# A change to a kernel

A Trainium2 kernel in Tile. Each change is traced through the code before it is run; then its result is given, and at the end why.

## The inputs

From the reference program:

~~~python
D_MODEL = 2048
BATCH = 1
SEQ = 256
DEPTH = 1
CHUNK = 64
N_MIXERS = 2
N_RWKV = (DEPTH + N_MIXERS - 1) // N_MIXERS
N_MAMBA = DEPTH // N_MIXERS
RWKV_HEAD = 64
RWKV_HEADS = D_MODEL // RWKV_HEAD
LORA_DECAY = 96
LORA_ICLR = 96
LORA_VALUE = 64
LORA_GATE = 256
GN_EPS = 64e-5
SSM_INNER = 2 * D_MODEL
SSM_HEAD = 64
SSM_HEADS = SSM_INNER // SSM_HEAD
SSM_GROUPS = 8
SSM_HPG = SSM_HEADS // SSM_GROUPS
SSM_STATE = 128
SSM_CONV = 4
SSM_BC = SSM_GROUPS * SSM_STATE
SSM_CONV_DIM = SSM_INNER + 2 * SSM_BC
SSM_PROJ = SSM_INNER + SSM_CONV_DIM + SSM_HEADS
FFN_HIDDEN = 5504
FFN_CONV = 3
RMS_EPS = 1e-6
N_MOD = 6
PLE_DIM = 256
ATTN_WIDTH = D_MODEL // 2
CONV_WIDTH = D_MODEL - ATTN_WIDTH
HEAD_DIM = 64
N_Q_HEADS = ATTN_WIDTH // HEAD_DIM
N_KV_HEADS = 4
GQA_GROUP = N_Q_HEADS // N_KV_HEADS
KV_WIDTH = N_KV_HEADS * HEAD_DIM
WINDOW = 128
BLOCK = 128
ROT_DIM = HEAD_DIM // 4
ROPE_THETA = 500000.0
CONV_K = 3
CONV_GROUPS = 16
EPS = 1e-6
NEG_INF = -1e30
def setup_inputs(seed=0):
    out = dict(first_inputs(seed))
    for name, value in second_inputs(seed + 1).items():
        if name != "x":
            out[name + "_2"] = value
    return out
def setup_inputs(seed=0):
    import zlib
    import numpy as np
    out = dict(_drawn_inputs(seed))
    spreads = {}
    factors = {'rwkv_w1': 4.282,
     'rwkv_w2': 4.278,
     'rwkv_a0': 3.441,
     'rwkv_ln_b': 8.0,
     'ffn_conv_b': 8.0,
     'norm_gain_2': 4.23,
     'q_norm_gain_2': 200.0,
     'k_norm_gain_2': 200.0,
     'attn_sinks_2': 64.0,
     'ple_gate_norm_gain_2': 198.5,
     'b_ple_gate_2': 200.0,
     'ple_norm_gain_2': 200.0,
     'w_ple_gate_2': 2.954}
    for name, (base, spread) in spreads.items():
        noise = np.random.default_rng([zlib.crc32(name.encode()), seed]).standard_normal(out[name].shape)
        drawn = base * np.exp(spread * noise) if base else spread * noise
        out[name] = jnp.asarray(drawn.astype(out[name].dtype))
    for name, factor in factors.items():
        out[name] = (out[name] * factor).astype(out[name].dtype)
    return out
~~~

## The kernel

This version passes the check below. Parts that the changes do not touch are left out, as marked.

~~~python
import numpy as np
from contextlib import ExitStack
from itertools import chain
import concourse.bass as bass
import concourse.tile as tile
from concourse import mybir
F32 = mybir.dt.float32
F32R = mybir.dt.float32r
AF = mybir.ActivationFunctionType
ALU = mybir.AluOpType
AX = mybir.AxisListType
PSUM = bass.MemoryType.PSUM
DRAM = bass.MemoryType.DRAM
P = 128
T = 256
D = 2048
KT = 16
NPAIR = 16
NFF = 43
RMS_EPS = 1e-6
GN_EPS = 64e-5
C1 = -0.5 * float(np.exp(-0.5))
IDN, ONE, BON, CEN, GMK, SEL, SMK = 0, 128, 256, 384, 512, 640, 672
NCST = 928
V_NPRE, V_MU, V_KK, V_KA, V_RK, V_LNW, V_LNB, V_W0, V_A0, V_NFP, V_NG2, V_PG2 = (
    0, 16, 112, 128, 144, 160, 176, 192, 208, 224, 240, 256)
V_ADAB, V_ADAT, V_CONV, V_CONV2 = 272, 368, 464, 808
V_NMP, V_NFPO = 832, 848
NVEC = 864
W2_ORDER = (8, 9, 10, 11, 12, 13, 14, 0, 1, 2, 3, 4, 5, 6, 15, 7)
D_KAH, D_KAC, D_W0H, D_A0H, D_AM, D_BM, D_AF, D_BF = 0, 16, 32, 48, 64, 80, 96, 112
def body(tc, A, out, tap=None):
    nc = tc.nc
    tap = tap or {}
    mark = tap.get("mark", lambda *a: None)
    top = ExitStack()
    V, S, G, PE, SP = nc.vector, nc.scalar, nc.gpsimd, nc.tensor, nc.sync
    mm = PE.matmul
    def pool(name, bufs=1, **kw):
        return tc.tile_pool(name=name, bufs=bufs, **kw)
# ... lines 41 to 44 left out
    hilo = top.enter_context(pool("hilo", 1))
    lora = ExitStack()
    lpool = lora.enter_context(pool("lora", 1))
# ... lines 48 to 50 left out
    drm = top.enter_context(pool("drm", 1, space=DRAM))
    PSB = {"g": 2, "m": 3, "s": 3}
    def ps(tag):
        return psp.tile([P, 512], F32, tag=tag, name="ps_" + tag, bufs=PSB[tag])
    def t_(pl, shape, tag, dt=F32, bufs=None):
        kw = {} if bufs is None else {"bufs": bufs}
        return pl.tile(shape, dt, tag=tag, name=tag, **kw)
    cst = t_(const, [P, NCST], "cst")
# ... lines 59 to 73 left out
    G.memset(epsr[:, 1:2], GN_EPS)
    def vcol(base, i):
        return vec[:, base + i:base + i + 1]
    dv = t_(const, [P, 128], "dv")
    def dcol(base, i):
        return dv[:, base + i:base + i + 1]
    V.tensor_scalar(dv[:, D_KAH:D_KAH + 16], vec[:, V_KA:V_KA + 16], 0.5, None, op0=ALU.mult)
    V.tensor_scalar(dv[:, D_KAC:D_KAC + 16], vec[:, V_KA:V_KA + 16], -0.5, 1.0, op0=ALU.mult, op1=ALU.add)
    V.tensor_scalar(dv[:, D_W0H:D_W0H + 32], vec[:, V_W0:V_W0 + 32], 0.5, None, op0=ALU.mult)
    cnt, share = [0], [3]
    def load(ap):
        raw = t_(rawp, [P, 2048], "raw")
        SP.dma_start(raw, ap)
        return raw
    def split(src):
        n = src.shape[-1]
        hi = t_(whl[0], [P, 1024], "whi", F32R)
        lo = t_(whl[0], [P, 1024], "wlo", F32R)
        S.activation(hi[:, :n], src, AF.Copy)
        cnt[0] += 1
        e = G if cnt[0] % share[0] == 0 else V
        e.tensor_sub(lo[:, :n], src, hi[:, :n])
        return hi, lo
    def fm_unit(ap, x, acc):
        raw = load(ap)
        xh, xl = x
        for hf in range(2):
            wh, wl = split(raw[:, hf * 1024:(hf + 1) * 1024])
            for k in range(8):
                kt = hf * 8 + k
                sl = slice(k * P, (k + 1) * P)
                mm(acc, wh[:, sl], xh[:, kt, :], start=(kt == 0), stop=False)
                mm(acc, wh[:, sl], xl[:, kt, :], start=False, stop=False)
                mm(acc, wl[:, sl], xh[:, kt, :], start=False, stop=(kt == KT - 1))
    def tm_units(ap, x, accs, blocks, lead=0):
        raw = None
        held = []
        def run(wts, bl, hf):
            wh, wl = wts
            for j, (key, kt, st, sp_) in enumerate(bl):
                a = accs(key)[hf]
                sl = slice(j * 512, (j + 1) * 512)
                xh, xl = x(kt, hf)
                mm(a, xh, wh[:, sl], start=st, stop=False)
                mm(a, xl, wh[:, sl], start=False, stop=False)
                mm(a, xh, wl[:, sl], start=False, stop=sp_)
        for i in range(0, len(blocks), 2):
            if i % 4 == 0:
                raw = load(ap[i // 4])
            o = (i % 4) * 512
            n = min(2, len(blocks) - i)
            wts = split(raw[:, o:o + n * 512])
            bl = blocks[i:i + n]
            run(wts, bl, 0)
            if i // 2 < lead:
                held.append((wts, bl))
                if i // 2 == lead - 1:
                    for w_, b_ in held:
                        run(w_, b_, 1)
            else:
                run(wts, bl, 1)
    def tm_accs():
        cur = {}
        def get(nb):
            if nb not in cur:
                tg = "g" if nb % 2 == 0 else "s"
                cur[nb] = [ps(tg), ps(tg)]
            return cur[nb]
        return get
    def halves(t):
        xh, xl = t
        return lambda kt, hf: (xh[:, kt, hf * P:(hf + 1) * P], xl[:, kt, hf * P:(hf + 1) * P])
    sil = t_(const, [P, KT], "sil")
    tmpc = t_(const, [P, KT], "tmpc")
    S.activation(tmpc, cT, AF.Tanh, scale=0.5)
    V.scalar_tensor_tensor(sil, tmpc, 1.0, cT, op0=ALU.add, op1=ALU.mult)
    V.tensor_scalar(sil, sil, 0.5, None, op0=ALU.mult)
    ada_pool = [1]
    def ada_group(seg, cg, accs):
        c0 = seg * D + cg * 512
        first = [True, True]
        for q in range(4):
            raw = load_ada(q, c0)
            for a in range(4):
                sc = sil[:, q * 4 + a:q * 4 + a + 1]
                w = 1 if a < ada_pool[0] else 0
                if accs[w] is None:
                    accs[w] = t_(accp, [P, 512], f"acc{w}", bufs=2 - w)
                acc = accs[w]
                if first[w]:
                    if w:
                        S.activation(acc, raw[:, a, :], AF.Copy, scale=sc)
                    else:
                        V.tensor_scalar(acc, raw[:, a, :], sc, None, op0=ALU.mult)
                elif w:
                    tp = t_(small, [P, 512], "nbr", bufs=1)
                    S.activation(tp, raw[:, a, :], AF.Copy, scale=sc)
                    G.tensor_tensor(acc, acc, tp, op=ALU.add)
                else:
                    V.scalar_tensor_tensor(acc, raw[:, a, :], sc, acc, op0=ALU.mult, op1=ALU.add)
                first[w] = False
            yield
    def load_ada(q, c0):
        raw = t_(rawp, [P, 2048], "raw").rearrange("p (a c) -> p a c", c=512)
        SP.dma_start(raw, A["ada_w"][q * 512:(q + 1) * 512, c0:c0 + 512].rearrange("(a p) c -> p a c", p=P))
        return raw
    def ada_fm(seg, cg, accs):
        p_ = ps("m")
        accs = [a for a in accs if a is not None]
        for i in range(4):
            for e, acc in enumerate(accs):
                mm(p_[:, i:i + 1], acc[:, i * P:(i + 1) * P], ones[:, 0:1], start=(e == 0), stop=(e == len(accs) - 1))
        r = t_(small, [P, 4], "adav")
        c = seg * 16 + cg * 4
        V.tensor_tensor(r, p_[:, 0:4], vec[:, V_ADAB + c:V_ADAB + c + 4], op=ALU.add)
        V.tensor_tensor(r, r, vec[:, V_ADAT + c:V_ADAT + c + 4], op=ALU.add)
        return r
    def ada_scale(seg, cg, base, nbase):
        accs = [None, None]
        yield from ada_group(seg, cg, accs)
        r = ada_fm(seg, cg, accs)
        V.scalar_tensor_tensor(dv[:, base + cg * 4:base + cg * 4 + 4], r, 1.0,
                               vec[:, nbase + cg * 4:nbase + cg * 4 + 4], op0=ALU.add, op1=ALU.mult)
    def ada_shift(seg, cg, base):
        accs = [None, None]
        yield from ada_group(seg, cg, accs)
        r = ada_fm(seg, cg, accs)
        V.tensor_copy(dv[:, base + cg * 4:base + cg * 4 + 4], r)
    def ada_row(seg, cg, nbase, dst):
        accs = [None, None]
        yield from ada_group(seg, cg, accs)
        r = ada_fm(seg, cg, accs)
        V.tensor_tensor(r, r, vec[:, nbase + cg * 4:nbase + cg * 4 + 4], op=ALU.mult)
        SP.dma_start(dst[0, cg * 512:(cg + 1) * 512].rearrange("(k p) -> p k", p=P), r)
    def rsqrt_cols(dst, src, scale, eps_col):
        S.activation(dst, src, AF.Sqrt, scale=scale, bias=epsr[:dst.shape[0], eps_col:eps_col + 1])
        V.reciprocal(dst, dst)
    pha = ExitStack()
    pa = pha.enter_context(pool("pa", 1, side="right"))
    h = t_(pa, [P, KT, T + 1], "h")
    SP.dma_start(h[:, :, 1:], A["xT"].rearrange("p (k t) -> p k t", t=T))
    G.memset(h[:, :, 0:1], 0.0)
    hx = h[:, :, 1:]
    xx = t_(pa, [P, KT, T], "xx")
    st = ps("g")
    S.activation(xx, hx, AF.Square)
    for kt in range(KT):
        mm(st[:, :T], ones, xx[:, kt, :], start=(kt == 0), stop=(kt == KT - 1))
    rstd = t_(pa, [P, 1, T], "rstd")
    rsqrt_cols(rstd[:, 0, :], st[:, :T], 1.0 / D, 0)
    V.tensor_tensor(hx, hx, rstd.broadcast_to([P, KT, T]), op=ALU.mult)
    def new_hilo(pl, tag, n=KT):
        return t_(pl, [P, n, T], tag + "h", F32R), t_(pl, [P, n, T], tag + "l", F32R)
    def mix(m, dst, g4):
        mt = t_(pa, [P, 4, T], "mt", bufs=2)
        for i in range(4):
            kt = g4 * 4 + i
            V.scalar_tensor_tensor(mt[:, i, :], xx[:, kt, :], vcol(V_MU, m * 16 + kt), hx[:, kt, :],
                                   op0=ALU.mult, op1=ALU.add)
        ks = slice(g4 * 4, g4 * 4 + 4)
        S.activation(dst[0][:, ks, :], mt, AF.Copy)
        (G if g4 % 2 else V).tensor_sub(dst[1][:, ks, :], mt, dst[0][:, ks, :])
    xv = new_hilo(pa, "y")
    share[0] = 1
    vacc = {}
    vtag = {0: "g", 1: "s", 2: "m"}
    def v_acc(nb):
        if nb not in vacc:
            tg = vtag[nb % 3]
            vacc[nb] = [ps(tg), ps(tg)]
        return vacc[nb]
    def v_part(g4):
        tm_units(A["w_v"][g4 * 3:(g4 + 1) * 3], halves(xv), v_acc,
                 [(nb, kt, kt == 0, kt == KT - 1) for kt in range(g4 * 4, g4 * 4 + 4) for nb in range(3)])
    def ada_all(*gens):
        for _ in chain(*gens):
            pass
    ada_all(ada_scale(1, 0, D_AM, V_NPRE))
    for g4 in range(4):
        ada_all(ada_shift(0, g4, D_BM))
        for kt in range(g4 * 4, g4 * 4 + 4):
            S.activation(hx[:, kt, :], hx[:, kt, :], AF.Identity, scale=dcol(D_AM, kt), bias=dcol(D_BM, kt))
        ks = slice(g4 * 4, g4 * 4 + 4)
        V.tensor_tensor(xx[:, ks, :], h[:, ks, 0:T], hx[:, ks, :], op=ALU.subtract)
        mix(2, xv, g4)
        if g4 < 3:
            ada_all(ada_scale(1, g4 + 1, D_AM, V_NPRE))
        v_part(g4)
    if "h" in tap:
        SP.dma_start(tap["h"].rearrange("p (k t) -> p k t", t=T), hx)
    vd = drm.tile([2, P, D], F32, tag="vd", name="vd")
    vlast = [None]
    def v_out(nb):
        for hf in range(2):
            vt = t_(pa, [P, 512], "vt", bufs=2)
            vlast[0] = S.activation(vt, vacc[nb][hf], AF.Copy)
            SP.dma_start(vd[hf, :, nb * 512:(nb + 1) * 512], vt)
    share[0] = 3
    for nb in range(3):
        v_out(nb)
    tm_units(A["w_v"][12:16], halves(xv), v_acc,
             [(3, kt, kt == 0, kt == KT - 1) for kt in range(KT)])
    mark("v1", vlast[0])
    v_out(3)
    mark("v2", vlast[0])
    gmd = drm.tile([1, D], F32, tag="gmd", name="gmd")
    gfd = drm.tile([1, D], F32, tag="gfd", name="gfd")
    ada = chain(*[ada_row(2, cg, V_NMP, gmd) for cg in range(4)],
                *[chain(ada_scale(4, g4, D_AF, V_NFP), ada_shift(3, g4, D_BF)) for g4 in range(4)])
    def new_mix(m, pl, tag):
        d_ = new_hilo(pl, tag)
        for g4 in range(4):
            mix(m, d_, g4)
        return d_
    lhid = {}
    for m, names in ((3, ("w",)), (4, ("a",)), (5, ("g0", "g1"))):
        xm = new_mix(m, pa if m == 4 else hilo, "y" if m == 4 else "x")
        for nm in names:
            u = {"w": 0, "a": 1, "g0": 2, "g1": 3}[nm]
            acc = ps("g")
            fm_unit(A["w_l1"][u], xm, acc[:, :T])
            hf_ = t_(pa, [P, T], "lh", bufs=2)
            if nm == "w":
                S.activation(hf_, acc[:, :T], AF.Tanh)
            elif nm == "a":
                S.activation(hf_, acc[:, :T], AF.Copy)
            else:
                S.activation(hf_, acc[:, :T], AF.Tanh, scale=0.5)
                V.tensor_scalar(hf_, hf_, 0.5, 0.5, op0=ALU.mult, op1=ALU.add)
            hh = t_(lpool, [P, T], "lhi" + nm, F32R)
            hl = t_(lpool, [P, T], "llo" + nm, F32R)
            S.activation(hh, hf_, AF.Copy)
            V.tensor_sub(hl, hf_, hh)
            lhid[nm] = (hh, hl)
            next(ada, None)
    kd = drm.tile([NPAIR, P, T], F32, tag="kd", name="kd")
    xk = new_mix(1, pa, "y")
    rk = []
    for w in range(4):
        rk.append(t_(lpool, [8, T], f"rk{w}"))
        for i in range(4):
            j = w * 4 + i
            acc = ps("g")
            fm_unit(A["w_k"][j], xk, acc[:, :T])
            kt_ = t_(pa, [P, T], "kt", bufs=2)
            S.activation(kt_, acc[:, :T], AF.Copy)
            SP.dma_start(kd[j], kt_)
            sq = t_(pa, [P, T], "ksq", bufs=2)
            sq_ = S.activation(sq, acc[:, :T], AF.Square, scale=vcol(V_KK, j))
            if i == 0:
                nacc = ps("m")
            mm(nacc[0:8, :T], cst[:, SEL + i * 8:SEL + i * 8 + 8], sq, start=(i == 0), stop=(i == 3))
            if j % 8 not in (0, 4, 7):
                next(ada, None)
        V.tensor_scalar(rk[w], nacc[0:8, :T], 1e-24, None, op0=ALU.max)
        S.activation(rk[w], rk[w], AF.Sqrt)
        V.reciprocal(rk[w], rk[w])
    mark("k", sq_)
    xr = new_mix(0, hilo, "x")
    pha.close()
    phb = ExitStack()
    pb = phb.enter_context(pool("pb", 1, side="right", reuse_waits="tile"))
    AR = t_(pb, [P, NPAIR, 4, P], "AR")
    BK = t_(pb, [P, NPAIR, 4, P], "BK")
    EC = t_(pb, [P, NPAIR, 4], "EC")
    phr = ExitStack()
    pr = phr.enter_context(pool("pr", 1, side="right", reuse_waits="tile"))
    gd = drm.tile([NPAIR, P, T], F32, tag="gd", name="gd")
    bd = drm.tile([NPAIR, P, T], F32, tag="bd", name="bd")
    def c3(t):
        return t.rearrange("p (c t) -> p c t", t=64)
    for j in range(NPAIR):
        w, i = divmod(j, 4)
        l2 = t_(pr, [P, 4, P], "l2", bufs=2)
        SP.dma_start(l2, A["w_l2"][j].rearrange("p (a c) -> p a c", c=P))
        l2h = t_(pr, [P, 4, P], "l2h", F32R, bufs=2)
        l2l = t_(pr, [P, 4, P], "l2l", F32R, bufs=2)
        S.activation(l2h, l2, AF.Copy)
        G.tensor_sub(l2l, l2, l2h)
        def low_rank(dst, parts):
            n = len(parts)
            for e, (q, nm) in enumerate(parts):
                hh, hl = lhid[nm]
                mm(dst, l2h[:, q, :], hh, start=(e == 0), stop=False)
                mm(dst, l2h[:, q, :], hl, start=False, stop=False)
                mm(dst, l2l[:, q, :], hh, start=False, stop=(e == n - 1))
        th = []
        for q, nm in ((0, "w"), (1, "a")):
            z = ps("m")
            low_rank(z[:, :T], [(q, nm)])
            t1 = t_(pr, [P, T], "th" + nm)
            S.activation(t1, z[:, :T], AF.Tanh, scale=0.5, bias=dcol(D_W0H if q == 0 else D_A0H, j))
            th.append(t1)
        S.activation(th[0], th[0], AF.Copy, bias=1.0)
        pc = t_(pr, [P, T], "pc")
        V.tensor_tensor_scan(pc, smask, th[0], 0.0, op0=ALU.mult, op1=ALU.add)
        ep = t_(pr, [P, 4, 65], "ep")
        G.memset(ep[:, :, 0:1], 1.0)
        S.activation(ep[:, :, 1:65], c3(pc), AF.Exp, scale=C1)
        em = t_(pr, [P, 4, 64], "em")
        S.activation(em, c3(pc), AF.Exp, scale=-C1)
        G.tensor_copy(EC[:, j, :], ep[:, :, 64])
        kr = t_(pr, [P, T], "kr", bufs=2)
        SP.dma_start(kr, kd[j])
        k2 = t_(pr, [P, T], "k2")
        S.activation(k2, th[1], AF.Identity, scale=dcol(D_KAH, j), bias=dcol(D_KAC, j))
        G.tensor_tensor(k2, k2, kr, op=ALU.mult)
        rb = ps("m")
        mm(rb[:, :T], selT[:, i, :], rk[w], start=True, stop=True)
        kn = t_(pr, [P, T], "kn")
        V.scalar_tensor_tensor(kn, kr, vcol(V_KK, j), rb[:, :T], op0=ALU.mult, op1=ALU.mult)
        ar, bk = AR[:, j], BK[:, j]
        V.scalar_tensor_tensor(ar[:, :, 0:64], c3(kn), -1.0, ep[:, :, 0:64], op0=ALU.mult, op1=ALU.mult)
        tm = t_(pr, [P, T], "tm")
        V.scalar_tensor_tensor(c3(tm), c3(th[1]), 1.0, em, op0=ALU.add, op1=ALU.mult)
        V.scalar_tensor_tensor(bk[:, :, 0:64], c3(tm), 0.5, c3(kn), op0=ALU.mult, op1=ALU.mult)
        G.tensor_tensor(bk[:, :, 64:128], c3(k2), em, op=ALU.mult)
        racc = ps("g")
        fm_unit(A["w_r"][j], xr, racc[:, :T])
        rr = racc[:, :T]
        V.tensor_tensor(ar[:, :, 64:128], c3(rr), ep[:, :, 1:65], op=ALU.mult)
        qb = t_(pr, [P, T], "qb", bufs=2)
        V.scalar_tensor_tensor(qb, rr, vcol(V_RK, j), k2, op0=ALU.mult, op1=ALU.mult)
        bb = ps("m")
        mm(bb[:, :T], bones, qb, start=True, stop=True)
        vl = t_(pr, [P, 2, P], "vl", bufs=2)
        SP.dma_start(vl, vd[:, :, j * P:(j + 1) * P].rearrange("h p c -> p h c"))
        tp = ps("s")
        for hf in range(2):
# ... lines 403 to 407 left out
        z = ps("s")
        low_rank(z[:, :T], [(2, "g0"), (3, "g1")])
        gs = t_(pr, [P, T], "gs", bufs=2)
        gs_ = S.activation(gs, z[:, :T], AF.Copy)
        SP.dma_start(gd[j], gs)
        if j % 8 not in (0, 4, 7):
            next(ada, None)
    mark("r", gs_)
    phr.close()
    whl_x.close()
    lora.close()
    phs = ExitStack()
    pc_ = phs.enter_context(pool("scan", 1, reuse_waits="tile"))
    ST = t_(pc_, [P, NPAIR, P], "ST")
    G.memset(ST, 0.0)
    yd = drm.tile([P, NPAIR, 2, 64], F32, tag="yd", name="yd")
    GT, UVs, NTs, XTs = {}, {}, {}, {}
    def diag_gram(w):
        a4 = t_(pc_, [P, 32, 64], "uv", bufs=2)
        ah = a4.rearrange("p (i h) t -> p i h t", h=2)
        for i8 in range(2):
            for hd in range(2):
                gp = ps("m")
                hs = slice(hd * 64, hd * 64 + 64)
                for e in range(2):
                    for i in range(8):
                        mm(gp[e * 64:e * 64 + 64, i * 64:(i + 1) * 64],
                           BK[hs, i8 * 8 + i, 2 * w + e, 0:64], AR[hs, i8 * 8 + i, 2 * w + e, 0:64],
                           start=True, stop=True)
                V.tensor_tensor(ah[:, i8 * 8:i8 * 8 + 8, hd, :], gp.rearrange("p (u t) -> p u t", t=64),
                                gmask[:, None, 0:64].broadcast_to([P, 8, 64]), op=ALU.mult)
        NT = t_(pc_, [P, 32, 32], "NT", bufs=2)
        for q in range(4):
            qs = slice(q * 32, q * 32 + 32)
            o = (q % 2) * 32
            i0_ = V.transpose(NT[qs], a4[qs, :, o:o + 32].rearrange("p u t -> p t u"))
        mark(f"dgram{w}", i0_)
        NTs[w] = NT
    def invert_diag(w, parts=((0, 32),)):
        NT = NTs[w]
        XT = t_(pc_, [P, 32, 32], "XT")
# ... lines 449 to 469 left out
        g4 = g_.rearrange("p (i h) t -> p i h t", h=2)
# ... lines 471 to 487 left out
    def bt_make(c):
        for i4 in range(4):
            bp = ps("m")
            for i in range(4):
                PE.transpose(bp[:, i * P:(i + 1) * P], BK[:, i4 * 4 + i, c, :], ident)
            S.activation(BK[:, i4 * 4:i4 * 4 + 4, c, :], bp.rearrange("p (c t) -> p c t", t=P), AF.Copy)
            yield
    def invert_off(c):
        Gt, XT = GT[c], XTs[c // 2]
        o = (c % 2) * 64
        QT = t_(pc_, [64, 32, 32], "TQ")
# ... lines 499 to 538 left out
        def stage_u(i4, rs):
            up = ps("s")
            for i in range(4):
                j = i4 * 4 + i
                for hd in range(2):
                    oh = slice(i * P + hd * 64, i * P + hd * 64 + 64)
                    mm(up[0:64, oh], Gt[0:64, j * 2 + hd, 0:64], rs[:, oh], start=True, stop=True)
            S.activation(uv[0:64, i4 * 4:i4 * 4 + 4, :].rearrange("p i d -> p (i d)"), up[0:64], AF.Copy)
# ... lines 547 to 587 left out
    def norm(c, ys):
# ... lines 589 to 596 left out
        for i8 in range(2):
# ... lines 598 to 622 left out
            if "yg" in tap:
                SP.dma_start(tap["yg"].rearrange("j p t -> p j t")[:, p8, cs], y3)
    def y_split(dst, src):
        S.activation(dst[:, 0], src, AF.Copy)
        V.tensor_sub(dst[:, 1], src, dst[:, 0])
# ... lines 628 to 630 left out
    for _ in range(2):
        next(dg)
    for _ in chain(dg, gram(0), gram(1), bt_make(0), bt_make(1), invert_off(0), invert_off(1)):
        pass
    ada_pool[0] = 2
    YS = {}
# ... lines 637 to 641 left out
        for e, _ in enumerate(chunk(c, YS[c])):
# ... lines 643 to 650 left out
        for _ in chain(dg if c == 0 else iter(()), pg, ng):
# ... lines 652 to 662 left out
    for i8, _ in enumerate(norm(3, YS[3])):
# ... lines 664 to 669 left out
    whl_x = ExitStack()
    whl[0] = whl_x.enter_context(pool("whl2", 3, reuse_waits="tile"))
    pho = ExitStack()
    po = pho.enter_context(pool("po", 1, side="right", reuse_waits="tile"))
    x1d = drm.tile([2, P, D], F32, tag="x1d", name="x1d")
    def sq_into(dst, src, pl):
        S.activation(t_(pl, [P, 512], "junk"), src, AF.Square, accum_out=dst)
    def rms_cols(pl, ssq, tag):
        rs = t_(pl, [P, 2], tag)
        for hf in range(2):
            V.tensor_reduce(rs[:, hf:hf + 1], ssq[:, hf, :], axis=AX.X, op=ALU.add)
            rsqrt_cols(rs[:, hf:hf + 1], rs[:, hf:hf + 1], 1.0 / D, 0)
        return rs
    def add_residual(pl, y, ssq, xt):
        rs = rms_cols(pl, ssq, "rsy")
        s2 = t_(small, [P, 2, 4], "ssq2")
        for hf in range(2):
            for nb in range(4):
                ns = slice(nb * 512, (nb + 1) * 512)
                V.scalar_tensor_tensor(xt[:, hf, ns], y[:, hf, ns], rs[:, hf:hf + 1], xt[:, hf, ns],
                                       op0=ALU.mult, op1=ALU.add)
                sq_into(s2[:, hf, nb:nb + 1], xt[:, hf, ns], pl)
        return s2
    def to_fm(pl, xt, ssq, dst, scale, bias=None):
        rs = rms_cols(pl, ssq, "rsx")
        dg = t_(pl, [P, 2, P], "dg")
        for hf in range(2):
            V.tensor_scalar(dg[:, hf, :], ident, rs[:, hf:hf + 1], None, op0=ALU.mult)
        for kt in range(KT):
# ... lines 699 to 705 left out
            else:
# ... lines 707 to 710 left out
                e.tensor_sub(dst[1][:, kt, :], tf, dst[0][:, kt, :])
    def tm_out(pl, acc, nb, y, grow, ssq):
        for hf in range(2):
            ns = slice(nb * 512, (nb + 1) * 512)
            V.tensor_tensor(y[:, hf, ns], acc[hf], grow[:, ns], op=ALU.mult)
            sq_into(ssq[:, hf, nb:nb + 1], acc[hf], pl)
# ... lines 717 to 723 left out
    for nb in range(4):
# ... lines 725 to 727 left out
        for _ in range(3):
            next(ada, None)
        tm_out(po, accs(nb), nb, y2, grow, ssq)
    for _ in ada:
        pass
    s2 = add_residual(po, y2, ssq, xt)
    for hf in range(2):
# ... lines 735 to 739 left out
    ed = drm.tile([2, P, D], F32, tag="ed", name="ed")
# ... lines 741 to 750 left out
    for nb in range(4):
        for hf in range(2):
# ... lines 753 to 757 left out
    phf = ExitStack()
    pf = phf.enter_context(pool("pf", 1, side="right", reuse_waits="tile"))
    ff = (t_(pf, [P, NFF, T], "ffh", F32R), t_(pf, [P, NFF, T], "ffl", F32R))
    ada = chain(*[ada_row(5, cg, V_NFPO, gfd) for cg in range(4)])
    ftag = ["g", "s", "g", "s", "s"]
    def conv(dst, src, taps, bias=None):
        if bias is None:
            S.activation(dst, src, AF.Copy, scale=taps[2])
        else:
            S.activation(dst, src, AF.Identity, scale=taps[2], bias=bias)
        V.scalar_tensor_tensor(dst[:, 1:], src[:, 0:T - 1], taps[1], dst[:, 1:], op0=ALU.mult, op1=ALU.add)
        V.scalar_tensor_tensor(dst[:, 2:], src[:, 0:T - 2], taps[0], dst[:, 2:], op0=ALU.mult, op1=ALU.add)
# ... lines 770 to 780 left out
        V.tensor_tensor(u[0], u[0], u[1], op=ALU.mult)
# ... lines 782 to 785 left out
    for _ in ada:
# ... lines 787 to 791 left out
    for hf in range(2):
# ... lines 793 to 795 left out
    for nb in range(4):
# ... lines 797 to 799 left out
    for nb in range(4):
# ... lines 801 to 805 left out
    ph2 = ExitStack()
    p2 = ph2.enter_context(pool("p2", 1, side="right", reuse_waits="tile"))
    am = t_(p2, [P, 416], "am")
    SP.dma_start(am, A["am"])
# ... lines 810 to 819 left out
    for nb in range(3):
        for hf in range(2):
# ... lines 822 to 825 left out
        for hf in range(2):
# ... lines 827 to 860 left out
    def attention(hp):
# ... lines 862 to 871 left out
        for b_, ks in ((0, slice(0, P)), (1, slice(P, 384))):
# ... lines 873 to 884 left out
        V.tensor_tensor(sm, sm, es, op=ALU.add)
        V.reciprocal(sm, sm)
        for i in range(2):
            for b_, ks in ((0, slice(0, P)), (1, slice(P, 384))):
                V.tensor_scalar(sc[:, i, ks], sc[:, i, ks], sm[:, b_, i:i + 1], None, op0=ALU.mult)
        yield
        o_ = ps("m")
        for i in range(2):
# ... lines 893 to 898 left out
            v0 = qkv[:, 0, 1280 + n * 64:1344 + n * 64]
            v1 = qkv[:, 1, 1280 + n * 64:1344 + n * 64]
            mm(o_[b, 0:P], v0, pT[:, 0:P], start=True, stop=True)
            mm(o_[b, P:T], v0, pT[:, P:T], start=True, stop=False)
            mm(o_[b, P:T], v1, pT[:, T:384], start=False, stop=True)
            yield
        oy = t_(p2, [P, T], "oy", bufs=2)
# ... lines 906 to 910 left out
    def fm_ps():
        n_ps[0] += 1
        return ps(ftag[n_ps[0] % 5])
    def silu2(acc):
        th_ = t_(p2, [P, T], "th2", bufs=2)
        S.activation(th_, acc, AF.Tanh, scale=0.5)
        V.scalar_tensor_tensor(th_, th_, 1.0, acc, op0=ALU.add, op1=ALU.mult)
        return th_
    def put_mix(kt, y):
        S.activation(mxs[0][:, kt, :], y, AF.Copy)
        V.tensor_sub(mxs[1][:, kt, :], y, mxs[0][:, kt, :])
    qk_norm()
    mxs = new_hilo(p2, "mx")
    for j in range(8):
        ag = attention(j)
        cc_ = t_(p2, [P, T], "cc", bufs=2)
        acc = fm_ps()
        fm_unit(A["w_i2f"][5 * j], h3, acc[:, :T])
        S.activation(cc_, acc[:, :T], AF.Copy)
        next(ag, None)
        acc = fm_ps()
        fm_unit(A["w_i2f"][5 * j + 1], h3, acc[:, :T])
        V.tensor_tensor(cc_, acc[:, :T], cc_, op=ALU.mult)
        cv = t_(p2, [P, T], "cv", bufs=2)
        o = V_CONV2 + 3 * j
        conv(cv, cc_, [vec[:, o + i:o + i + 1] for i in range(3)])
        next(ag, None)
        next(ag, None)
        acc = fm_ps()
        fm_unit(A["w_i2f"][5 * j + 2], h3, acc[:, :T])
        V.tensor_tensor(cv, acc[:, :T], cv, op=ALU.mult)
        next(ag, None)
        acc = fm_ps()
        fm_unit(A["w_i2f"][5 * j + 3], h3, acc[:, :T])
        sg = silu2(acc[:, :T])
        V.scalar_tensor_tensor(cv, cv, 0.5, sg, op0=ALU.mult, op1=ALU.mult)
        put_mix(8 + j, cv)
        for _ in ag:
            pass
        acc = fm_ps()
        fm_unit(A["w_i2f"][5 * j + 4], h3, acc[:, :T])
        sg = silu2(acc[:, :T])
        V.scalar_tensor_tensor(att[j], att[j], 0.5, sg, op0=ALU.mult, op1=ALU.mult)
        put_mix(j, att[j])
    if "mix" in tap:
        for kt in range(KT):
            mo = t_(p2, [P, T], "mo", bufs=2)
            V.tensor_tensor(mo, mxs[0][:, kt, :], mxs[1][:, kt, :], op=ALU.add)
            SP.dma_start(tap["mix"][kt], mo)
    accs = tm_accs()
    s3 = t_(small, [P, 2, 4], "ssq2")
    for nb in range(4):
        tm_units(A["w_o2"][nb * 4:nb * 4 + 4], halves(mxs), accs,
                 [(nb, kt, e == 0, e == KT - 1) for e, kt in enumerate(W2_ORDER)])
        for hf in range(2):
            x_ = xt[:, hf, nb * 512:(nb + 1) * 512]
            V.tensor_tensor(x_, x_, accs(nb)[hf], op=ALU.add)
            sq_into(s3[:, hf, nb:nb + 1], x_, p2)
    if "x3" in tap:
        SP.dma_start(tap["x3"].rearrange("(h p) d -> p h d", p=P), xt)
    h3 = new_hilo(p2, "h3")
    to_fm(p2, xt, s3, h3, lambda kt: vcol(V_PG2, kt))
    et = t_(hilo, [P, 2, D], "xh")
    ers = rms_cols(p2, esq, "ers")
    for hf in range(2):
        SP.dma_start(et[:, hf, :], ed[hf])
    for nb in range(4):
        ns = slice(nb * 512, (nb + 1) * 512)
        gb = t_(small, [P, 512], "nbr", bufs=1)
        SP.dma_start(gb, A["ple_row"][:, ns].broadcast_to([P, 512]))
        for hf in range(2):
            V.scalar_tensor_tensor(et[:, hf, ns], et[:, hf, ns], ers[:, hf:hf + 1], gb, op0=ALU.mult, op1=ALU.mult)
    accs = tm_accs()
    for nb in range(4):
        ns = slice(nb * 512, (nb + 1) * 512)
        bg = t_(small, [P, 512], "nbr", bufs=1)
        SP.dma_start(bg, A["bg_row"][:, ns].broadcast_to([P, 512]))
        tm_units(A["w_g2"][nb * 4:nb * 4 + 4], halves(h3), accs, [(nb, kt, kt == 0, kt == KT - 1) for kt in range(KT)])
        for hf in range(2):
            zt = t_(p2, [P, 512], "zt", bufs=2)
            V.tensor_tensor(zt, accs(nb)[hf], bg, op=ALU.add)
            S.activation(zt, zt, AF.Sigmoid)
            V.tensor_tensor(zt, zt, et[:, hf, ns], op=ALU.mult)
            V.tensor_tensor(zt, zt, xt[:, hf, ns], op=ALU.add)
            SP.dma_start(out[hf * P:(hf + 1) * P, ns], zt)
    ph2.close()
    whl_x.close()
    top.close()
def _fm(w):
    k, n = w.shape
    return np.ascontiguousarray(
        w.reshape(k // P, P, n // P, P).transpose(2, 1, 0, 3).reshape(n // P, P, k))
def _blocks(w, order):
    b = np.stack([w[kt * P:(kt + 1) * P, nb * 512:(nb + 1) * 512] for nb, kt in order])
    return np.ascontiguousarray(b.reshape(-1, 4, P, 512).transpose(0, 2, 1, 3).reshape(-1, P, 2048))
def _cols(v):
    return v.reshape(-1, P).T
def _pad(w, n):
    z = np.zeros((w.shape[0], n), w.dtype)
    z[:, :w.shape[1]] = w
    return z
def _consts():
    f = np.float32
    cst = np.zeros((P, NCST), f)
    i = np.arange(P)
    same = (i[:, None] // 64 == i[None, :] // 64)
    cst[:, IDN:IDN + P] = np.eye(P)
    cst[:, ONE:ONE + P] = 1
    cst[:, BON:BON + P] = same
    cst[:, CEN:CEN + P] = np.eye(P) - same / 64.0
    s, t = i[:, None] % 64, i[None, :] % 64
    cst[:, GMK:GMK + P] = np.where(i[None, :] < 64, s < t, s <= t)
    for j in range(4):
        for h in range(2):
            cst[h * 64:(h + 1) * 64, SEL + j * 8 + 2 * j + h] = 1
    cst[:, SMK:SMK + T] = (np.arange(T) % 64 != 0)[None, :]
    selT = np.zeros((8, 4, P), f)
    for j in range(4):
        for h in range(2):
            selT[2 * j + h, j, h * 64:(h + 1) * 64] = 1
    q = np.arange(P)[:, None]
    am = np.zeros((P, 384 + 32), f)
    k0 = np.arange(P)[None, :]
    am[:, 0:128] = np.where(k0 <= q, 0, -1e30)
    am[:, 128:256] = np.where(k0 > q, 0, -1e30)
    am[:, 256:384] = np.where(k0 <= q, 0, -1e30)
    inv = np.power(f(500000.0), -np.arange(8, dtype=f) * f(2.0) / f(16))
    ang = np.arange(T, dtype=f)[:, None] * inv[None, :]
    for hf in range(2):
        am[:, 384 + hf * 8:392 + hf * 8] = np.cos(ang[hf * P:(hf + 1) * P])
        am[:, 400 + hf * 8:408 + hf * 8] = np.sin(ang[hf * P:(hf + 1) * P])
    return cst, selT.reshape(8, 512), am
def _pack(i):
    a = {}
    a["cst"], a["selT"], a["am"] = _consts()
    x = i["x"][0]
    a["x"] = x
    a["xT"] = x.T.reshape(KT, P, T).transpose(1, 0, 2).reshape(P, KT * T)
    a["cT"] = _cols(i["c"][0])
    a["pT"] = i["p_2"][0, 0].T.reshape(2, P, T).transpose(1, 0, 2).reshape(P, 2 * T)
    mu = i["rwkv_mu"][0]
    cols = [_cols(i["norm_mix_pre"][0])] + [_cols(mu[m]) for m in range(6)]
    for n in ("rwkv_k_k", "rwkv_k_a", "rwkv_r_k", "rwkv_ln_w", "rwkv_ln_b", "rwkv_w0", "rwkv_a0",
              "norm_ffn_pre", "norm_gain_2", "ple_gate_norm_gain_2"):
        cols.append(_cols(i[n][0].reshape(-1)))
    cols += [_cols(i["ada_b"]), _cols(i["ada_table"][0])]
    cw = np.concatenate([i["ffn_conv_w"][0], i["ffn_conv_b"]], 0)
    cw = cw.reshape(4, 2, NFF, P).transpose(3, 2, 1, 0).reshape(P, 4 * 2 * NFF)
    cols.append(cw)
    c2 = i["conv_w_2"][0].reshape(3, 8, P).transpose(2, 1, 0).reshape(P, 24)
    cols += [c2, _cols(i["norm_mix_post"][0]), _cols(i["norm_ffn_post"][0])]
    a["vec"] = np.concatenate(cols, 1)
    a["ada_w"] = i["ada_w"]
    for n, k in (("ple_row", "ple_norm_gain_2"), ("bg_row", "b_ple_gate_2"), ("qg_row", "q_norm_gain_2"), ("kg_row", "k_norm_gain_2"),
                 ("sink_row", "attn_sinks_2")):
        a[n] = i[k].reshape(1, -1)
    wr = i["rwkv_w_rkv"][0]
    a["w_r"], a["w_k"] = _fm(wr[0]), _fm(wr[1])
    a["w_v"] = _blocks(wr[2], [(nb, kt) for kt in range(KT) for nb in range(3)] + [(3, kt) for kt in range(KT)])
    a["w_l1"] = _fm(np.concatenate([_pad(i["rwkv_w1"][0], P), _pad(i["rwkv_a1"][0], P), i["rwkv_g1"][0]], 1))
    w2 = _pad(i["rwkv_w2"][0].T, P).T
    a2 = _pad(i["rwkv_a2"][0].T, P).T
    g2 = i["rwkv_g2"][0]
    l2 = np.stack([w2, a2, g2[:P], g2[P:]])
    a["w_l2"] = l2.reshape(4, P, NPAIR, P).transpose(2, 1, 0, 3).reshape(NPAIR, P, 512)
    nbk = lambda w: _blocks(w, [(nb, kt) for nb in range(w.shape[1] // 512) for kt in range(w.shape[0] // P)])
    a["w_o"] = nbk(i["rwkv_w_o"][0])
    f1 = _fm(i["ffn_w_in"][0])
    a["w_f1"] = f1[np.arange(2 * NFF).reshape(2, NFF).T.reshape(-1)]
    a["w_f2"] = nbk(i["ffn_w_out"][0])
    wi = i["w_in_2"][0]
    a["w_i2t"] = nbk(wi[:, 0:1536])
    fi = _fm(wi[:, 1536:])
    a["w_i2f"] = fi[[q * 8 + j for j in range(8) for q in (2, 3, 1, 4, 0)]]
    a["w_o2"] = _blocks(i["w_out_2"][0], [(nb, kt) for nb in range(4) for kt in W2_ORDER])
    a["w_g2"] = nbk(i["w_ple_gate_2"][0])
    a["w_proj"] = _blocks(i["w_ple_proj_2"][0], [(nb, kt) for nb in range(4) for kt in range(2)])
    return {k: np.ascontiguousarray(v) for k, v in a.items()}
def kernel(**inputs):
    import concourse.bacc as _bacc
    from concourse.bass_utils import run_bass_kernel_spmd as _run
    packed = _pack({k: np.asarray(v) for k, v in inputs.items()})
    nc = _bacc.Bacc("TRN2", target_bir_lowering=False, num_devices=1)
    arrays, aps = {}, {}
    for name, a in packed.items():
        arrays["in_" + name] = a
        aps[name] = nc.dram_tensor("in_" + name, a.shape, mybir.dt.from_np(a.dtype), kind="ExternalInput").ap()
    out = nc.dram_tensor("out_0", (T, D), F32, kind="ExternalOutput").ap()
    with tile.TileContext(nc) as tc:
        body(tc, aps, out)
    r = _run(nc, [arrays], core_ids=[0])
    return r.results[0]["out_0"].reshape(1, T, D)
~~~

## The check

Each version is built for the chip and then run in the instruction-level simulator with its race detector on. The run must end, and the outputs must be finite and agree with the reference within bounds. A version can fail by a data race, a semaphore race, a deadlock, NaN or inf, wrong values, a read of memory that it has not written, or a refusal by the build. The simulator fills memory that was never written with NaN and refuses most reads of bytes that still belong to an earlier tile. Tile gives a tile its slot at its first write; tiles of one tag take their slots in the order in which the code first writes them, while other ready work may be reordered; a deadlock over slots is found when the kernel is built.

## Change 1, to the kernel above

~~~diff
--- before.py
+++ after.py
@@ -219,117 +219,135 @@
     S.activation(xx, hx, AF.Square)
     for kt in range(KT):
         mm(st[:, :T], ones, xx[:, kt, :], start=(kt == 0), stop=(kt == KT - 1))
-    rstd = t_(pa, [P, 1, T], "rstd")
+    rstd = t_(pa, [P, 1, T], "ksq", bufs=2)
     rsqrt_cols(rstd[:, 0, :], st[:, :T], 1.0 / D, 0)
     V.tensor_tensor(hx, hx, rstd.broadcast_to([P, KT, T]), op=ALU.mult)
-    def new_hilo(pl, tag, n=KT):
-        return t_(pl, [P, n, T], tag + "h", F32R), t_(pl, [P, n, T], tag + "l", F32R)
-    def mix(m, dst, g4):
+    def new_hilo(pl, tag, n=KT, **kw):
+        return t_(pl, [P, n, T], tag + "h", F32R, **kw), t_(pl, [P, n, T], tag + "l", F32R, **kw)
+    def mix(m, g4, dst, ks):
         mt = t_(pa, [P, 4, T], "mt", bufs=2)
         for i in range(4):
             kt = g4 * 4 + i
             V.scalar_tensor_tensor(mt[:, i, :], xx[:, kt, :], vcol(V_MU, m * 16 + kt), hx[:, kt, :],
                                    op0=ALU.mult, op1=ALU.add)
-        ks = slice(g4 * 4, g4 * 4 + 4)
         S.activation(dst[0][:, ks, :], mt, AF.Copy)
-        (G if g4 % 2 else V).tensor_sub(dst[1][:, ks, :], mt, dst[0][:, ks, :])
-    xv = new_hilo(pa, "y")
-    share[0] = 1
-    vacc = {}
-    vtag = {0: "g", 1: "s", 2: "m"}
-    def v_acc(nb):
-        if nb not in vacc:
-            tg = vtag[nb % 3]
-            vacc[nb] = [ps(tg), ps(tg)]
-        return vacc[nb]
-    def v_part(g4):
-        tm_units(A["w_v"][g4 * 3:(g4 + 1) * 3], halves(xv), v_acc,
-                 [(nb, kt, kt == 0, kt == KT - 1) for kt in range(g4 * 4, g4 * 4 + 4) for nb in range(3)])
-    def ada_all(*gens):
-        for _ in chain(*gens):
-            pass
-    ada_all(ada_scale(1, 0, D_AM, V_NPRE))
-    for g4 in range(4):
-        ada_all(ada_shift(0, g4, D_BM))
-        for kt in range(g4 * 4, g4 * 4 + 4):
-            S.activation(hx[:, kt, :], hx[:, kt, :], AF.Identity, scale=dcol(D_AM, kt), bias=dcol(D_BM, kt))
-        ks = slice(g4 * 4, g4 * 4 + 4)
-        V.tensor_tensor(xx[:, ks, :], h[:, ks, 0:T], hx[:, ks, :], op=ALU.subtract)
-        mix(2, xv, g4)
-        if g4 < 3:
-            ada_all(ada_scale(1, g4 + 1, D_AM, V_NPRE))
-        v_part(g4)
-    if "h" in tap:
-        SP.dma_start(tap["h"].rearrange("p (k t) -> p k t", t=T), hx)
-    vd = drm.tile([2, P, D], F32, tag="vd", name="vd")
-    vlast = [None]
-    def v_out(nb):
-        for hf in range(2):
-            vt = t_(pa, [P, 512], "vt", bufs=2)
-            vlast[0] = S.activation(vt, vacc[nb][hf], AF.Copy)
-            SP.dma_start(vd[hf, :, nb * 512:(nb + 1) * 512], vt)
-    share[0] = 3
-    for nb in range(3):
-        v_out(nb)
-    tm_units(A["w_v"][12:16], halves(xv), v_acc,
-             [(3, kt, kt == 0, kt == KT - 1) for kt in range(KT)])
-    mark("v1", vlast[0])
-    v_out(3)
-    mark("v2", vlast[0])
+        (G if cnt[0] % 2 else V).tensor_sub(dst[1][:, ks, :], mt, dst[0][:, ks, :])
+        return dst
     gmd = drm.tile([1, D], F32, tag="gmd", name="gmd")
     gfd = drm.tile([1, D], F32, tag="gfd", name="gfd")
-    ada = chain(*[ada_row(2, cg, V_NMP, gmd) for cg in range(4)],
-                *[chain(ada_scale(4, g4, D_AF, V_NFP), ada_shift(3, g4, D_BF)) for g4 in range(4)])
-    def new_mix(m, pl, tag):
-        d_ = new_hilo(pl, tag)
-        for g4 in range(4):
-            mix(m, d_, g4)
-        return d_
+    vd = drm.tile([2, P, D], F32, tag="vd", name="vd")
+    kd = drm.tile([NPAIR, P, T], F32, tag="kd", name="kd")
+    adag = [chain(ada_scale(1, g4, D_AM, V_NPRE), ada_shift(0, g4, D_BM)) for g4 in range(4)]
+    ada = chain(*[chain(ada_scale(4, g4, D_AF, V_NFP), ada_shift(3, g4, D_BF)) for g4 in range(4)],
+                *[ada_row(2, cg, V_NMP, gmd) for cg in range(4)])
+    adag.append(ada)
+    xv = t_(hilo, [P, 2, 2, 4, T], "xl", F32R)
+    vac = t_(hilo, [P, 2, D], "xh")
+    kac = t_(pa, [P, NPAIR, T], "kac")
+    lac = t_(pa, [P, 4, T], "lac")
+    rk = [t_(lpool, [8, T], f"rk{w}") for w in range(4)]
+    n_pp = [0]
+    def pp():
+        n_pp[0] += 1
+        return ps(("g", "s", "g", "s", "s")[n_pp[0] % 5])
+    def put(dst, acc, g4):
+        if g4 == 0:
+            S.activation(dst, acc, AF.Copy)
+        else:
+            V.tensor_tensor(dst, dst, acc, op=ALU.add)
+    def v_unit(g4, nb, x):
+        raw = load(A["w_v"][g4 * 4 + nb])
+        a = [pp(), pp()]
+        for q in range(2):
+            wh, wl = split(raw[:, q * 1024:(q + 1) * 1024])
+            for hf in range(2):
+                hs = slice(hf * P, hf * P + P)
+                for i in range(2):
+                    kt = q * 2 + i
+                    sl = slice(i * 512, i * 512 + 512)
+                    mm(a[hf], x[0][:, kt, hs], wh[:, sl], start=(kt == 0), stop=False)
+                    mm(a[hf], x[1][:, kt, hs], wh[:, sl], start=False, stop=False)
+                    mm(a[hf], x[0][:, kt, hs], wl[:, sl], start=False, stop=(kt == 3))
+        ns = slice(nb * 512, nb * 512 + 512)
+        for hf in range(2):
+            put(vac[:, hf, ns], a[hf], g4)
+            if g4 == 3:
+                SP.dma_start(vd[hf, :, ns], vac[:, hf, ns])
+    def fm_part(raw, xs, dst, g4):
+        for q in range(2):
+            wh, wl = split(raw[:, q * 1024:(q + 1) * 1024])
+            acc = pp()
+            for i in range(2):
+                x = xs[q * 2 + i]
+                o = slice(i * T, i * T + T)
+                for kt in range(4):
+                    sl = slice((i * 4 + kt) * P, (i * 4 + kt + 1) * P)
+                    mm(acc[:, o], wh[:, sl], x[0][:, kt, :], start=(i == 0 and kt == 0), stop=False)
+                    mm(acc[:, o], wh[:, sl], x[1][:, kt, :], start=False, stop=False)
+                    mm(acc[:, o], wl[:, sl], x[0][:, kt, :], start=False, stop=(i == 1 and kt == 3))
+            put(dst[:, q * 2:q * 2 + 2, :], acc.rearrange("p (a t) -> p a t", t=T), g4)
+    def k_norm(w):
+        nacc = ps("m")
+        for i in range(4):
+            j = w * 4 + i
+            SP.dma_start(kd[j], kac[:, j, :])
+            sq = t_(pa, [P, T], "ksq", bufs=2)
+            sq_ = S.activation(sq, kac[:, j, :], AF.Square, scale=vcol(V_KK, j))
+            mm(nacc[0:8, :T], cst[:, SEL + i * 8:SEL + i * 8 + 8], sq, start=(i == 0), stop=(i == 3))
+        V.tensor_scalar(rk[w], nacc[0:8, :T], 1e-24, None, op0=ALU.max)
+        S.activation(rk[w], rk[w], AF.Sqrt)
+        V.reciprocal(rk[w], rk[w])
+        return sq_
     lhid = {}
-    for m, names in ((3, ("w",)), (4, ("a",)), (5, ("g0", "g1"))):
-        xm = new_mix(m, pa if m == 4 else hilo, "y" if m == 4 else "x")
-        for nm in names:
-            u = {"w": 0, "a": 1, "g0": 2, "g1": 3}[nm]
-            acc = ps("g")
-            fm_unit(A["w_l1"][u], xm, acc[:, :T])
-            hf_ = t_(pa, [P, T], "lh", bufs=2)
+    def lora_hidden():
+        for u, nm in enumerate(("w", "a", "g0", "g1")):
+            hf_ = lac[:, u, :]
             if nm == "w":
-                S.activation(hf_, acc[:, :T], AF.Tanh)
-            elif nm == "a":
-                S.activation(hf_, acc[:, :T], AF.Copy)
-            else:
-                S.activation(hf_, acc[:, :T], AF.Tanh, scale=0.5)
+                S.activation(hf_, hf_, AF.Tanh)
+            elif u >= 2:
+                S.activation(hf_, hf_, AF.Tanh, scale=0.5)
                 V.tensor_scalar(hf_, hf_, 0.5, 0.5, op0=ALU.mult, op1=ALU.add)
             hh = t_(lpool, [P, T], "lhi" + nm, F32R)
             hl = t_(lpool, [P, T], "llo" + nm, F32R)
             S.activation(hh, hf_, AF.Copy)
             V.tensor_sub(hl, hf_, hh)
             lhid[nm] = (hh, hl)
-            next(ada, None)
-    kd = drm.tile([NPAIR, P, T], F32, tag="kd", name="kd")
-    xk = new_mix(1, pa, "y")
-    rk = []
-    for w in range(4):
-        rk.append(t_(lpool, [8, T], f"rk{w}"))
-        for i in range(4):
-            j = w * 4 + i
-            acc = ps("g")
-            fm_unit(A["w_k"][j], xk, acc[:, :T])
-            kt_ = t_(pa, [P, T], "kt", bufs=2)
-            S.activation(kt_, acc[:, :T], AF.Copy)
-            SP.dma_start(kd[j], kt_)
-            sq = t_(pa, [P, T], "ksq", bufs=2)
-            sq_ = S.activation(sq, acc[:, :T], AF.Square, scale=vcol(V_KK, j))
-            if i == 0:
-                nacc = ps("m")
-            mm(nacc[0:8, :T], cst[:, SEL + i * 8:SEL + i * 8 + 8], sq, start=(i == 0), stop=(i == 3))
-            if j % 8 not in (0, 4, 7):
-                next(ada, None)
-        V.tensor_scalar(rk[w], nacc[0:8, :T], 1e-24, None, op0=ALU.max)
-        S.activation(rk[w], rk[w], AF.Sqrt)
-        V.reciprocal(rk[w], rk[w])
-    mark("k", sq_)
-    xr = new_mix(0, hilo, "x")
+    share[0] = 2
+    for _ in adag[0]:
+        pass
+    for g4 in range(4):
+        nxt = adag[g4 + 1]
+        for kt in range(g4 * 4, g4 * 4 + 4):
+            S.activation(hx[:, kt, :], hx[:, kt, :], AF.Identity, scale=dcol(D_AM, kt), bias=dcol(D_BM, kt))
+        ks = slice(g4 * 4, g4 * 4 + 4)
+        V.tensor_tensor(xx[:, ks, :], h[:, ks, 0:T], hx[:, ks, :], op=ALU.subtract)
+        xv4 = mix(2, g4, (xv[:, g4 % 2, 0], xv[:, g4 % 2, 1]), slice(0, 4))
+        full = slice(0, 4)
+        xl1 = []
+        for nb in range(4):
+            v_unit(g4, nb, xv4)
+            next(nxt, None)
+            if nb < 3:
+                xl1.append(mix(3 + nb, g4, new_hilo(pa, "y", 4, bufs=3), full))
+        fm_part(load(A["w_l1"][g4]), (xl1[0], xl1[1], xl1[2], xl1[2]), lac, g4)
+        xk = mix(1, g4, new_hilo(pa, "y", 4, bufs=3), full)
+        if g4 == 3:
+            lora_hidden()
+            xr = new_hilo(hilo, "x")
+        for w in range(4):
+            fm_part(load(A["w_k"][g4 * 4 + w]), (xk,) * 4, kac[:, w * 4:w * 4 + 4, :], g4)
+            next(nxt, None)
+            if g4 == 3:
+                mix(0, w, xr, slice(w * 4, w * 4 + 4))
+                sq_ = k_norm(w)
+        if g4 < 3:
+            for _ in nxt:
+                pass
+        if g4 == 3:
+            mark("group3", sq_)
+    share[0] = 3
+    if "h" in tap:
+        SP.dma_start(tap["h"].rearrange("p (k t) -> p k t", t=T), hx)
     pha.close()
     phb = ExitStack()
     pb = phb.enter_context(pool("pb", 1, side="right", reuse_waits="tile"))
@@ -1000,6 +1018,10 @@
     k, n = w.shape
     return np.ascontiguousarray(
         w.reshape(k // P, P, n // P, P).transpose(2, 1, 0, 3).reshape(n // P, P, k))
+def _groups(w):
+    n = w.shape[1] // 512
+    return np.ascontiguousarray(
+        w.reshape(4, 4, P, n, 4, P).transpose(0, 3, 2, 4, 1, 5).reshape(4 * n, P, 2048))
 def _blocks(w, order):
     b = np.stack([w[kt * P:(kt + 1) * P, nb * 512:(nb + 1) * 512] for nb, kt in order])
     return np.ascontiguousarray(b.reshape(-1, 4, P, 512).transpose(0, 2, 1, 3).reshape(-1, P, 2048))
@@ -1065,9 +1087,9 @@
                  ("sink_row", "attn_sinks_2")):
         a[n] = i[k].reshape(1, -1)
     wr = i["rwkv_w_rkv"][0]
-    a["w_r"], a["w_k"] = _fm(wr[0]), _fm(wr[1])
-    a["w_v"] = _blocks(wr[2], [(nb, kt) for kt in range(KT) for nb in range(3)] + [(3, kt) for kt in range(KT)])
-    a["w_l1"] = _fm(np.concatenate([_pad(i["rwkv_w1"][0], P), _pad(i["rwkv_a1"][0], P), i["rwkv_g1"][0]], 1))
+    a["w_r"], a["w_k"] = _fm(wr[0]), _groups(wr[1])
+    a["w_v"] = _blocks(wr[2], [(nb, g * 4 + k) for g in range(4) for nb in range(4) for k in range(4)])
+    a["w_l1"] = _groups(np.concatenate([_pad(i["rwkv_w1"][0], P), _pad(i["rwkv_a1"][0], P), i["rwkv_g1"][0]], 1))
     w2 = _pad(i["rwkv_w2"][0].T, P).T
     a2 = _pad(i["rwkv_a2"][0].T, P).T
     g2 = i["rwkv_g2"][0]
~~~

### Trace

1. The hunks, in order.
- `rstd` moves to tag "ksq", bufs=2, in `pa`.
- `new_hilo` takes `**kw`. `mix` takes a destination slice and picks its engine from `cnt[0] % 2`.
- The V, LoRA and K passes become one loop over four K groups. `xv` goes to hilo tag "xl" and `vac` to hilo tag "xh". `kac` and `lac` are in `pa`, and "yh"/"yl" have 3 slots of 4 k-tiles. PSUM tags come from `pp()`.
- `ada` is rebuilt: scale/shift for segments 4 and 3 come first, `ada_row(2, ...)` into `gmd` last. Its `next` calls move.
- `_groups` is added, and `w_k`, `w_l1` and `w_v` are packed anew.

2. Packing. `_groups` reshapes to (g, kt, p, n, a, c) and transposes to (g, n, p, a, kt, c), so a row's offset is a*512 + kt*128 + c. `fm_part` takes half q and then `(i * 4 + kt) * P`, so a = 2q+i, and stores into `dst[:, q*2:q*2+2]`. First trip: q=0, i=0 is columns 0:128. Last trip: q=1, i=1, kt=3 is columns 1920:2048. For `w_k`, index `g4 * 4 + w` matches n=4; for `w_l1`, index `g4` matches n=1. `w_v` is ordered g, nb, k in blocks of four, so `g4 * 4 + nb` holds four k-tiles, two per 1024 columns. These agree.

3. PSUM flags in `fm_part`. The two halves of one bank are 0:256 and 256:512, and only `start=(i == 0 and kt == 0)` sets the flag. Does the second half add onto stale data? The Trainium skill's page on PSUM says the first flag clears the bits of the whole 2 KiB bank on the written quadrants, and an unflagged matmul overwrites where the bit is clear. The first matmul with i=1 therefore overwrites and the next ones add. Both halves lie in one bank of one tile, where two TensorE instructions get queue order from Tile, so the matmul with i=1 does not go ahead of the flagged matmul. Closed.

4. PSUM slots. `pp()` yields s, g, s, s, g and repeats. `v_unit` holds two accumulators, at most two of "s" (3 slots) or one of "g" (2 slots). `fm_part` holds one. `nacc` and `ada_fm` use "m" (3 slots), with at most one of each live. No slot cycle.

5. "y" slots. In g4=0, `xl1` takes three slots. `xk` is the fourth, first written by `mix(1, ...)` after `fm_part(load(A["w_l1"][g4]), ...)`, the last reader of all three. In g4=1 the new `xl1[2]` may need the slot of the old `xk`, whose four `fm_part` readers are earlier in the code. No wait points forward.

6. Hilo slots. `xr` needs tags "xh" and "xl", one slot each, held by `vac` and `xv`. Its first write is `mix(0, 0, xr, ...)` in g4=3, after all `v_unit(3, nb)` matmuls and the four pairs of `vd` stores. Both tiles are 16 KiB, like `xr`. `xv[:, g4 % 2, ...]` is rewritten two groups later, and the readers of group g4-2 are earlier accesses of the same tile. Closed.

7. Space in `pa`, in bytes: h 16448, xx 16384, mt 8192, ksq 2048, kac 16384, lac 4096, y 24576, total 88128. The next phase with the same hilo, lora and weight pools has AR and BK 65536 plus EC 256, and at least 28688 in `pr` (l2, l2h, l2l 12288; the others 16400), about 94480. The passing kernel already fits that phase, so the new `pa` fits beside the same pools.

8. Operands and first writes. `put` writes with `S.activation` at g4=0 and later does `V.tensor_tensor(dst, dst, acc)` with one PSUM input, which is legal. GpSimd in `mix` touches SBUF only. `vac`, `kac` and `lac` are written at g4=0 before any read. `rk[w]` is written by `V.tensor_scalar(rk[w], nacc...)` before the r loop. `lhid` is filled at g4=3 from finished sums. `rstd` has the byte size of `sq`, and its only reader precedes the first `sq`.

9. Modulation for the next group. `adag[g4 + 1]` has 8 yields and receives 8 calls, then `for _ in nxt: pass` runs its tail for g4<3. D_AM and D_BM of group g4+1 are complete before `S.activation(hx[:, kt, :], ...)` reads them. Group 0 is drained before the loop.

10. The rebuilt `ada`. Each of its twelve parts yields 4 times, 48 in all, and the code after a part's last yield runs at the following call. Before the change, the four `ada_row(2, ...)` parts came first, so the last store into `gmd` ran at call 17. The calls were 4 in the LoRA loop, 10 in the K loop and 10 in the r loop, 24 in all. `gmd` was complete before the scan.

11. The same count now. At g4=3, `nxt` is `ada`: 4 calls after `v_unit` and 4 after `fm_part`, so 8. The r loop adds 10, making 18. Calls 1 to 32 belong to the scale/shift parts. Row 0 stores at call 37, row 1 at 41, row 2 at 45 and row 3 at 49. After the r loop no byte of `gmd` has been written.

12. Who needs `gmd`, and when? `tm_out(po, accs(nb), nb, y2, grow, ssq)` multiplies the `w_o` output by `grow`. Segment 2 times `V_NMP` (norm_mix_post) exists only in `gmd`, so `grow` must be loaded from it before `tm_out` with nb=0. The load's line is left out (717 to 727). The printed drain `for _ in ada: pass` stands after all four `tm_out` calls, which suits scale/shift (D_AF and D_BF are for `to_fm`) but is too late for rows.

13. Can the scan supply the missing calls? Its lines are partly left out. If the load precedes the nb loop, the scan must make 49 - 18 = 31 calls. With 31 there, the former version would have reached 24 + 31 = 55, past its 49, and both the 12 calls in the `w_o` loop and the drain would do nothing. The former count closes at 48 with 12 calls in the scan: 24 + 12 + 12. With 12, the new count is 30 at the load, with none of the row parts begun. Even after three calls at nb=0 it is 33, before row 0's store at 37.

14. Consequence. The load of `grow` is traced before the stores into `gmd`, so no read-after-write edge can exist. Tile sees a read followed by later writes. The DMA reads a DRAM tile that nothing has written. The simulator fills such memory with NaN.

15. Weighing. Packing, accumulation flags, slots and space close. The order of the parts of `ada` does not: `gmd` is read before its rows exist, on every schedule, unless the hidden scan makes at least 31 calls, which the former budget argues against. The forecast is a read of never-written memory, with NaN from the same bytes as the nearest alternative label.

Verdict before the run: it reads memory that it has not written, or goes out of bounds (chance of passing: 12 in 100).

### Result

The version produced NaN or inf.

~~~text
NonfiniteError: gmd_130 has 262144 nan elements, 100%
~~~

## Trying a fix

Steps 11 to 14 found it: `gmd_130` is `gmd`, read before any `ada_row(2, ...)` store, and 262144 is 128 * 2048, likely the row broadcast into `grow`. The rebuilt `ada` set it off; a repair must put all four stores before that load.

~~~diff
--- before.py
+++ after.py
@@ -239,6 +239,6 @@
     kd = drm.tile([NPAIR, P, T], F32, tag="kd", name="kd")
     adag = [chain(ada_scale(1, g4, D_AM, V_NPRE), ada_shift(0, g4, D_BM)) for g4 in range(4)]
-    ada = chain(*[chain(ada_scale(4, g4, D_AF, V_NFP), ada_shift(3, g4, D_BF)) for g4 in range(4)],
-                *[ada_row(2, cg, V_NMP, gmd) for cg in range(4)])
+    ada = chain(*[ada_row(2, cg, V_NMP, gmd) for cg in range(4)],
+                *[chain(ada_scale(4, g4, D_AF, V_NFP), ada_shift(3, g4, D_BF)) for g4 in range(4)])
     adag.append(ada)
     xv = t_(hilo, [P, 2, 2, 4, T], "xl", F32R)
~~~

Rows first, the stores into `gmd` fall at calls 5, 9, 13 and 17. Group 3 makes 8 calls and the r loop 10, so 18 precede the scan, one to spare. Scale and shift parts left over finish in `for _ in ada` before `D_AF` and `D_BF` are needed. No tile grows. The remaining risk is a wrong value that NaN hid, in the new packing or accumulation; the trace closed both. Chance of passing: 88 in 100.

The patched version passed the check.

The pass confirms that the stores into `gmd` now precede its read, and that the new packing and sums agree within the bounds; the patched version was not run on a chip. The patch cures the fault. It gives up only the new order of the parts of `ada`. Draining the row parts before the load of `grow` would also do. That load and the scan's calls are left out, so their places stay likely.

## Why change 1 failed

A load waits only for stores that the code issues before it: code order makes the dependence, and a drain placed later cannot supply it. Tile takes a dependence from the accesses already traced. Before the change the rows led `ada`, and their last store ran at call 17 of the 24 made before the scan. A chip would be harmed too (not run): the program loads DRAM bytes it has not yet written, whatever they hold.

The trace in hindsight. The forecast was right about the failure and its cause, but its verdict named the wrong label: the run was reported as NaN or inf, which step 15 had kept only as the nearest alternative. Steps 11 and 12 decided it, and both hold. Steps 12 and 13 rested on left-out lines: the place of the `grow` load, and the guess of 12 calls in the scan. The 100% settles the doubt in part: not even row 0's store came before the load. If the load stands after the scan and ahead of the `nb` loop, the scan makes at most 18 calls, since 18 + 19 would reach 37. The exact 12 stays unconfirmed. Step 8 was wrong to give `rstd` only one reader: `V.reciprocal(dst, dst)` in `rsqrt_cols` reads it too, also before the first `sq`, so its conclusion stands. The pass of the patched version bears out the closing of packing, accumulation flags, slots and space in steps 2 to 7.

To carry over. When parts of a generator chain that is advanced by scattered `next` calls are reordered, or those calls are moved, count the calls made before each consumer against the call at which each part's code after its last `yield` runs. A drain placed after the consumer does not help, since the store is then traced after the read.
